# A change to a kernel

A Trainium2 kernel in Tile. Each change is traced through the code before it is run; then its result is given, and at the end why.

## The reference

~~~python
import jax, jax.numpy as jnp
from jax import lax
import numpy as np
D_MODEL = 1024
BATCH = 1
SEQ = 1024
DEPTH = 1
D_RNN = 1024
RNN_HEADS = 16
RNN_HEAD_DIM = D_RNN // RNN_HEADS
CONV_WIDTH = 4
RG_C = 8.0
D_SGU = 1024
SGU_GROUPS = 8
SGU_GROUP_DIM = D_SGU // SGU_GROUPS
CHUNK = 128
IN_COLS = 2 * D_RNN + 2 * D_SGU + 2 * D_MODEL
SPLIT_POINTS = (D_RNN, 2 * D_RNN, 2 * D_RNN + D_SGU, 2 * D_RNN + 2 * D_SGU, 2 * D_RNN + 2 * D_SGU + D_MODEL)
D_FF = -(-8 * D_MODEL // (3 * 256)) * 256
EPS = 1e-6
kernel_name = "hybrid_rglru_chunked_sgu_gated_block"
def rms_norm(x, g):
    xf = x.astype(jnp.float32)
    y = xf * lax.rsqrt(jnp.mean(xf * xf, axis=-1, keepdims=True) + EPS)
    return (y * g.astype(jnp.float32)).astype(x.dtype)
def layer_norm(x, g, b):
    xf = x.astype(jnp.float32)
    mu = jnp.mean(xf, axis=-1, keepdims=True)
    var = jnp.mean(jnp.square(xf - mu), axis=-1, keepdims=True)
    y = (xf - mu) * lax.rsqrt(var + EPS)
    return (y * g.astype(jnp.float32) + b.astype(jnp.float32)).astype(x.dtype)
def causal_depthwise_conv(x, w, b):
    s = x.shape[1]
    xp = jnp.pad(x, ((0, 0), (CONV_WIDTH - 1, 0), (0, 0)))
    y = b
    for k in range(CONV_WIDTH):
        y = y + xp[:, k:k + s, :] * w[k]
    return y
def rg_lru(x, w_a, b_a, w_x, b_x, lam):
    bsz, s, _ = x.shape
    xh = x.reshape(bsz, s, RNN_HEADS, RNN_HEAD_DIM)
    r = jax.nn.sigmoid(jnp.einsum('bshd,hde->bshe', xh, w_a) + b_a).reshape(bsz, s, D_RNN)
    i = jax.nn.sigmoid(jnp.einsum('bshd,hde->bshe', xh, w_x) + b_x).reshape(bsz, s, D_RNN)
    log_a = -RG_C * r.astype(jnp.float32) * jax.nn.softplus(-lam.astype(jnp.float32))
    a = jnp.exp(log_a)
    gated_x = jnp.sqrt(-jnp.expm1(2.0 * log_a)) * (i * x).astype(jnp.float32)
    def combine(c1, c2):
        a1, b1 = c1
        a2, b2 = c2
        return a1 * a2, a2 * b1 + b2
    _, h = lax.associative_scan(combine, (a, gated_x), axis=1)
    return h.astype(x.dtype)
def chunked_sgu(u, v, ln_g, ln_b, w_s, b_s):
    bsz, s, _ = v.shape
    n_chunks = s // CHUNK
    v = layer_norm(v, ln_g, ln_b)
    vc = v.reshape(bsz, n_chunks, CHUNK, SGU_GROUPS, SGU_GROUP_DIM)
    causal = jnp.tril(jnp.ones((CHUNK, CHUNK), dtype=bool))
    w = jnp.where(causal[None], w_s, jnp.zeros_like(w_s))
    mixed = jnp.einsum('gts,bnsgd->bntgd', w, vc) + b_s.T[None, None, :, :, None]
    return u * mixed.reshape(bsz, s, D_SGU)
def setup_inputs(seed: int = 0) -> dict:
    key = jax.random.key(seed)
    ks = jax.random.split(key, 24)
    f32 = jnp.float32
    def nrm(k, shape, scale):
        return jax.random.normal(k, shape, f32) * scale
    a_c = jax.random.uniform(ks[10], (DEPTH, D_RNN), f32, 0.9, 0.999)
    p = a_c ** (1.0 / RG_C)
    rg_lambda = jnp.log(p) - jnp.log1p(-p)
    return {
        "x": nrm(ks[0], (BATCH, SEQ, D_MODEL), 1.0),
        "norm_mix_g": 1.0 + nrm(ks[1], (DEPTH, D_MODEL), 0.02),
        "w_in": nrm(ks[2], (DEPTH, D_MODEL, IN_COLS), D_MODEL ** -0.5),
        "conv_w": nrm(ks[3], (DEPTH, CONV_WIDTH, D_RNN), CONV_WIDTH ** -0.5),
        "conv_b": nrm(ks[4], (DEPTH, D_RNN), 0.01),
        "rg_wa": nrm(ks[5], (DEPTH, RNN_HEADS, RNN_HEAD_DIM, RNN_HEAD_DIM), RNN_HEAD_DIM ** -0.5),
        "rg_ba": nrm(ks[6], (DEPTH, RNN_HEADS, RNN_HEAD_DIM), 0.01),
        "rg_wx": nrm(ks[7], (DEPTH, RNN_HEADS, RNN_HEAD_DIM, RNN_HEAD_DIM), RNN_HEAD_DIM ** -0.5),
        "rg_bx": nrm(ks[8], (DEPTH, RNN_HEADS, RNN_HEAD_DIM), 0.01),
        "rg_lambda": rg_lambda,
        "sgu_ln_g": 1.0 + nrm(ks[11], (DEPTH, D_SGU), 0.02),
        "sgu_ln_b": nrm(ks[12], (DEPTH, D_SGU), 0.01),
        "sgu_ws": nrm(ks[13], (DEPTH, SGU_GROUPS, CHUNK, CHUNK), CHUNK ** -0.5),
        "sgu_bs": 1.0 + nrm(ks[14], (DEPTH, SGU_GROUPS, CHUNK), 0.02),
        "w_proj_a": nrm(ks[15], (DEPTH, D_RNN, D_MODEL), D_RNN ** -0.5),
        "w_proj_b": nrm(ks[16], (DEPTH, D_SGU, D_MODEL), D_SGU ** -0.5),
        "w_out": nrm(ks[17], (DEPTH, D_MODEL, D_MODEL), D_MODEL ** -0.5),
        "norm_ffn_g": 1.0 + nrm(ks[18], (DEPTH, D_MODEL), 0.02),
        "w_gate_up": nrm(ks[19], (DEPTH, D_MODEL, 2 * D_FF), D_MODEL ** -0.5),
        "w_down": nrm(ks[20], (DEPTH, D_FF, D_MODEL), D_FF ** -0.5),
        "norm_final_g": 1.0 + nrm(ks[21], (D_MODEL,), 0.02),
    }
def reference(x, norm_mix_g, w_in, conv_w, conv_b, rg_wa, rg_ba, rg_wx, rg_bx, rg_lambda,
              sgu_ln_g, sgu_ln_b, sgu_ws, sgu_bs, w_proj_a, w_proj_b, w_out,
              norm_ffn_g, w_gate_up, w_down, norm_final_g):
    for l in range(DEPTH):
        h = rms_norm(x, norm_mix_g[l])
        proj = h @ w_in[l]
        rnn_x, rnn_gate, sgu_u, sgu_v, gate_a, gate_b = jnp.split(proj, SPLIT_POINTS, axis=-1)
        rnn_x = causal_depthwise_conv(rnn_x, conv_w[l], conv_b[l])
        y_a = jax.nn.gelu(rnn_gate) * rg_lru(rnn_x, rg_wa[l], rg_ba[l], rg_wx[l], rg_bx[l], rg_lambda[l])
        y_b = chunked_sgu(jax.nn.gelu(sgu_u), jax.nn.gelu(sgu_v), sgu_ln_g[l], sgu_ln_b[l], sgu_ws[l], sgu_bs[l])
        merged = jax.nn.sigmoid(gate_a) * (y_a @ w_proj_a[l]) + jax.nn.sigmoid(gate_b) * (y_b @ w_proj_b[l])
        x = x + merged @ w_out[l]
        h = rms_norm(x, norm_ffn_g[l])
        g, u = jnp.split(h @ w_gate_up[l], 2, axis=-1)
        x = x + (jax.nn.silu(g) * u) @ w_down[l]
    return rms_norm(x, norm_final_g)
_first_inputs = setup_inputs
def setup_inputs(seed=0):
    import zlib
    import numpy as np
    out = dict(_first_inputs(seed))
    spreads = {}
    factors = {'norm_mix_g': 4.09,
     'conv_b': 10.852,
     'rg_ba': 64.0,
     'rg_bx': 64.0,
     'sgu_ln_g': 37.916,
     'sgu_ln_b': 64.0,
     'sgu_bs': 26.892,
     'norm_ffn_g': 15.495,
     'norm_final_g': 7.528}
    for name, (base, spread) in spreads.items():
        noise = np.random.default_rng([zlib.crc32(name.encode()), seed]).standard_normal(out[name].shape)
        drawn = base * np.exp(spread * noise) if base else spread * noise
        out[name] = __import__('jax').numpy.asarray(drawn.astype(out[name].dtype))
    for name, factor in factors.items():
        out[name] = (out[name] * factor).astype(out[name].dtype)
    return out
_narrow_inputs = setup_inputs
def setup_inputs(seed=0):
    out = dict(_narrow_inputs(seed))
    wider = {'conv_b': 3.31,
     'rg_ba': 4.71,
     'rg_bx': 4.9,
     'sgu_ln_g': 3.5,
     'sgu_ln_b': 4.22,
     'sgu_bs': 3.38,
     'norm_final_g': 3.09}
    for name, times in wider.items():
        mean = out[name].mean()
        out[name] = (mean + times * (out[name] - mean)).astype(out[name].dtype)
    return out
_drawn_inputs = setup_inputs
def setup_inputs(seed=0):
    import zlib
    import numpy as np
    out = dict(_drawn_inputs(seed))
    spreads = {}
    factors = {}
    for name, (base, spread) in spreads.items():
        noise = np.random.default_rng([zlib.crc32(name.encode()), seed]).standard_normal(out[name].shape)
        drawn = base * np.exp(spread * noise) if base else spread * noise
        out[name] = __import__('jax').numpy.asarray(drawn.astype(out[name].dtype))
    for name, factor in factors.items():
        out[name] = (out[name] * factor).astype(out[name].dtype)
    return out
~~~

## The kernel

This version passes the check below.

~~~python
from contextlib import ExitStack
import concourse.bass as bass
import concourse.tile as tile
from concourse import mybir
from concourse.masks import make_identity
from concourse._compat import with_exitstack
F32 = mybir.dt.float32
F32R = mybir.dt.float32r
AF = mybir.ActivationFunctionType
ALU = mybir.AluOpType
P = 128
T = 1024
D = 1024
NT = T // P
NK = D // P
HALF = 512
CONV = 4
GROUPS = 8
DFF = 2816
NF = DFF // P
CHUNKS = [(0, 2)] + [(k, 4) for k in range(2, NF, 4)]
NCH = len(CHUNKS)
EPS = 1e-6
RG_C = 8.0
PV = {}
_o = 0
for _name, _n in (("conv_w", 32), ("conv_b", 8), ("ba", 8), ("bx", 8), ("lam", 8), ("ln_g", 8), ("ln_b", 8)):
    PV[_name] = (_o, _o + _n)
    _o += _n
NPV = _o
RNN_X, RNN_GATE, SGU_U, SGU_V, GATE_A, GATE_B = 0, 8, 16, 24, 32, 40
def hs(h):
    return slice(h * HALF, (h + 1) * HALF)
def ts(t):
    return slice(t * P, (t + 1) * P)
@with_exitstack
def block_kernel(ctx: ExitStack, tc: tile.TileContext, a: dict, out: bass.AP):
    nc = tc.nc
    act, dve, pool, pe = nc.scalar, nc.vector, nc.gpsimd, nc.tensor
    const = ctx.enter_context(tc.tile_pool(name="const", bufs=1))
    slots = ctx.enter_context(tc.tile_pool(name="slots", bufs=7))
    wpool = ctx.enter_context(tc.tile_pool(name="wpool", bufs=2))
    psum = ctx.enter_context(tc.tile_pool(name="psum", bufs=8, space=bass.MemoryType.PSUM))
    dram = ctx.enter_context(tc.tile_pool(name="dram", bufs=1, space=bass.MemoryType.DRAM))
    small = ctx.enter_context(tc.tile_pool(name="small", bufs=4))
    def blocks(name):
        return [[dram.tile([P, 4, HALF], F32, name=f"{name}{h}{kh}") for kh in range(2)] for h in range(2)]
    ya_d, yb_d, mb_d = blocks("ya_d"), blocks("yb_d"), blocks("mb_d")
    sga_d = [dram.tile([P, T], F32, name=f"sga_d{f}") for f in range(NK)]
    sgb_d = [dram.tile([P, T], F32, name=f"sgb_d{f}") for f in range(NK)]
    mix_d = [dram.tile([P, GROUPS // 2, T], F32, name=f"mix_d{q}") for q in range(2)]
    ff_d = [dram.tile([P, nk, T], F32, name=f"ff_d{c}") for c, (_, nk) in enumerate(CHUNKS)]
    def ps(name):
        return psum.tile([P, HALF], F32, name=name, tag="ps")
    def slot(name, shape=(P, 4, 2, HALF), dt=F32R):
        return slots.tile(list(shape), dt, name=name, tag="s")
    def split(hi, lo, src, eng=None):
        act.activation(hi, src, AF.Copy)
        (eng or dve).tensor_sub(lo, src, hi.bitcast(F32))
    def mm3(o, lh, ll, rh, rl, start, stop, **kw):
        pe.matmul(o, lh, rh, start=start, stop=False, **kw)
        pe.matmul(o, lh, rl, start=False, stop=False, **kw)
        pe.matmul(o, ll, rh, start=False, stop=stop, **kw)
    clock = [0]
    due = {}
    def later(n, fn):
        due.setdefault(clock[0] + n, []).append(fn)
    def tick():
        clock[0] += 1
        for fn in due.pop(clock[0], []):
            fn()
    loads, queue, where, left, ready = [], [], {}, [], {}
    state = {"load": 0, "next": 0, "limit": 0}
    def enqueue(ld, key, make):
        where[key] = len(queue)
        left[ld] += 1
        queue.append((ld, key, make))
    def new_load(src, nk=4):
        loads.append([src, nk, None])
        left.append(0)
        return len(loads) - 1
    def start_loads():
        while state["load"] < len(loads) and (state["load"] < 2 or left[state["load"] - 2] == 0):
            ld = loads[state["load"]]
            ld[2] = wpool.tile([P, 4, HALF], F32, name=f"wraw{state['load']}", tag="wraw")
            nc.sync.dma_start(ld[2][:, :ld[1]], ld[0])
            state["load"] += 1
    def pump(upto):
        while state["next"] < min(upto, len(queue)):
            start_loads()
            ld, key, make = queue[state["next"]]
            ready[key] = make(loads[ld][2])
            left[ld] -= 1
            state["next"] += 1
        start_loads()
    def weight(key):
        i = where[key]
        pump(i + 1)
        pump(min(i + 1 + AHEAD, state["limit"]))
        return ready[key]
    def allow(n):
        state["limit"] = n
        pump(min(n, state["next"] + 1))
    def split_w(src, name):
        hl = wpool.tile([P, 2, HALF], F32R, name=name, tag="whl", bufs=8)
        split(hl[:, 0], hl[:, 1], src)
        return hl
    def plan_tm(name, src, nk, raws):
        for j in range(raws):
            ld = new_load(src[j], nk)
            for k in range(nk):
                key = (name, j * nk + k)
                enqueue(ld, key, lambda raw, k=k, key=key: split_w(raw[:, k], f"{key[0]}_{key[1]}"))
    LEFT = {"M1": "A11", "M2": "A12", "M3": "S4", "M4": "A22", "M5": "S1", "M6": "S2", "M7": "S3"}
    STEADY = ("M1", "M6", "M2", "M7", "M5", "M4", "M3")
    FIRST = ("M1", "M6", "M5", "M2", "M7", "M4", "M3")
    NORMED = ("M1", "M2", "M6", "M5", "M7", "M4", "M3")
    cur, postponed = {"misc": None}, []
    def plan(names, srcs, order=STEADY):
        lds = [new_load(s) for s in srcs]
        for m in order:
            for name, ld in zip(names, lds):
                def make(raw, name=name, m=m):
                    b11, b21, b12, b22 = (raw[:, i] for i in range(4))
                    if m == "M1":
                        return split_w(b11, f"{name}_b11")
                    if m == "M2":
                        return split_w(b21, f"{name}_b21")
                    if m == "M6":
                        dve.tensor_sub(b11, b12, b11)
                        dve.tensor_sub(b12, b22, b12)
                        ready[(name, "b22")] = split_w(b22, f"{name}_b22")
                        dve.tensor_sub(b22, b22, b11)
                        return split_w(b22, f"{name}_t2")
                    if m == "M7":
                        return split_w(b12, f"{name}_t3")
                    if m == "M5":
                        return split_w(b11, f"{name}_t1")
                    if m == "M4":
                        dve.tensor_sub(b21, b21, b22)
                        return split_w(b21, f"{name}_t4")
                    return ready[(name, "b22")]
                enqueue(ld, (name, m), make)
    def wino(name, ops, c11, c21, c12, c22, c21_dst=None, order=STEADY):
        t, done = {}, set()
        def u(n):
            t[n] = cur["misc"].tile([P, HALF], F32, name=f"{name}_{n}", tag="u", bufs=6)
            return t[n]
        def post(m):
            done.add(m)
            if m == "M1":
                act.activation(u("y1"), t["p1"], AF.Copy)
            elif m == "M2":
                c11(t["p1"])
            elif m == "M6":
                dve.tensor_add(u("u2"), t["y1"], t["p2"])
            elif m == "M7":
                dve.tensor_add(u("u3"), t["y1"], t["p2"])
            elif m == "M4":
                d = t["y1"] if c21_dst is None else c21_dst
                dve.tensor_add(d, t["y1"], t["p2"])
                c21(d)
            elif m == "M3":
                dve.tensor_add(t["u2"], t["u2"], t["p3"])
                c12(t["u2"])
            if m in ("M5", "M7") and {"M5", "M7"} <= done:
                dve.tensor_add(t["u3"], t["u3"], t["p3"])
                c22(t["u3"])
        for m in order:
            w = weight((name, m))
            x = ops[LEFT[m]]
            p = {"M1": "p1", "M2": "p1", "M6": "p2", "M7": "p2", "M4": "p2", "M5": "p3", "M3": "p3"}[m]
            start, stop = m in ("M1", "M6", "M5"), m in ("M2", "M4", "M3")
            if start:
                t[p] = ps(f"{name}_{p}")
            for k in range(4):
                mm3(t[p], w[:, 0, ts(k)], w[:, 1, ts(k)], x[:, k, 0], x[:, k, 1], start and k == 0,
                    stop and k == 3, skip_group_check=True)
            if cur["misc"] is None:
                postponed.append(lambda m=m: post(m))
            else:
                post(m)
            yield
    def run(*gens, hooks=()):
        gens, i = list(gens), 0
        while gens:
            for g in list(gens):
                try:
                    next(g)
                except StopIteration:
                    gens.remove(g)
                    continue
                tick()
                if i < len(hooks) and hooks[i] is not None:
                    hooks[i]()
                i += 1
    def operands(st, name):
        ops = {}
        (a11, a12), (a21, a22) = st
        def put(key, src, ks):
            if key not in ops:
                ops[key] = slot(f"{name}_{key}")
            for k in ks:
                split(ops[key][:, k, 0], ops[key][:, k, 1], src[:, k])
        def s2(ks):
            if "S2" not in ops:
                ops["S2"] = slot(f"{name}_S2")
            for k in ks:
                pool.tensor_sub(a11[:, k], a11[:, k], a21[:, k])
                s = cur["misc"].tile([P, HALF], F32, name=f"{name}_s2{k}", tag="u", bufs=6)
                pool.tensor_sub(s, a22[:, k], a11[:, k])
                split(ops["S2"][:, k, 0], ops["S2"][:, k, 1], s)
                pool.tensor_add(a21[:, k], a21[:, k], a22[:, k])
        def s4(ks):
            for k in ks:
                pool.tensor_sub(a12[:, k], a12[:, k], a22[:, k])
                pool.tensor_add(a12[:, k], a12[:, k], a11[:, k])
        lo, hi = (0, 1), (2, 3)
        def piece(fn, *x):
            return lambda: fn(*x)
        def both(*fns):
            return lambda: [fn() for fn in fns]
        res = [piece(put, "A11", a11, lo + hi), piece(s2, lo), piece(s2, hi)]
        for key, src in (("S1", a21), ("A12", a12), ("S3", a11), ("A22", a22), ("S4", a12)):
            for ks in (lo, hi):
                f = piece(put, key, src, ks)
                res.append(both(f, piece(s4, ks)) if key == "A22" else f)
        return ops, res
    AHEAD = 5
    for hf in range(2):
        plan_tm(f"wv{hf}", a["w_v"][2 * hf:2 * hf + 2], 4, 2)
    plan(["u0", "u1"], [a["w_u"][0], a["w_u"][1]], FIRST)
    IN = ["r0", "u2", "r1", "u3", "r2", "g0", "r3", "g1", "r4", "g2", "r5", "g3", "r6", "g4", "r7", "g5", "g6", "g7"]
    for n in IN:
        plan([n], [a[f"w_{n[0]}"][int(n[1])]])
    for n in "ba":
        plan([f"p{n}0", f"p{n}1"], [a[f"w_p{n}"][0], a[f"w_p{n}"][1]], FIRST)
        for q in (2, 3):
            plan([f"p{n}{q}"], [a[f"w_p{n}"][q]])
    for hf in range(2):
        plan_tm(f"wo{hf}", a["w_out"][2 * hf:2 * hf + 2], 4, 2)
    plan(["f0", "f1"], [a["w_gu"][0], a["w_gu"][1]], NORMED)
    for f in range(2, NF):
        plan([f"f{f}"], [a["w_gu"][f]])
    for c, (k, nk) in enumerate(CHUNKS):
        for hf in range(2):
            plan_tm(f"wd{c}{hf}", [a["w_down"][hf][:, k:k + nk]], nk, 1)
    pv = const.tile([P, NPV], F32, name="pv")
    eps_t = const.tile([P, 1], F32, name="eps_t")
    ident = const.tile([P, P], F32, name="ident")
    dve.memset(eps_t, EPS)
    make_identity(nc, ident)
    act.activation(small.tile([P, 1], F32, name="warm"), eps_t, AF.Sqrt)
    def par(name, f):
        o = PV[name][0] + f
        return pv[:, o:o + 1]
    def rstd_of(var, scale, name):
        s = small.tile([P, 4], F32, name=name, tag="rstd")
        dve.tensor_scalar(s[:, 0:1], var, scale, EPS, ALU.mult, ALU.add)
        act.activation(s[:, 1:2], var, AF.Sqrt, scale=scale, bias=eps_t)
        dve.reciprocal(s[:, 1:2], s[:, 1:2])
        dve.scalar_tensor_tensor(s[:, 2:3], s[:, 0:1], s[:, 1:2], s[:, 1:2], ALU.mult, ALU.mult)
        dve.tensor_scalar(s[:, 2:3], s[:, 2:3], -0.5, 1.5, ALU.mult, ALU.add)
        dve.tensor_mul(s[:, 3:4], s[:, 2:3], s[:, 1:2])
        return s[:, 3:4]
    def normed(dst, src, gain, name, halves=1):
        n = D // halves
        ssq = small.tile([P, 2], F32, name=f"{name}_ssq", tag="ssq")
        cols = [slice(i * n, (i + 1) * n) for i in range(halves)]
        for i, c in enumerate(cols):
            act.activation(dst[:, c], src[:, c], AF.Square, accum_out=ssq[:, i:i + 1])
        if halves == 2:
            dve.tensor_add(ssq[:, 0:1], ssq[:, 0:1], ssq[:, 1:2])
        r = rstd_of(ssq[:, 0:1], 1.0 / D, name)
        for c in cols:
            dve.scalar_tensor_tensor(dst[:, c], src[:, c], r, gain[:, c], ALU.mult, ALU.mult)
            yield c
    def transposed(src, name):
        res = []
        for q in range(2):
            tp = ps(f"{name}_t{q}")
            for j in range(4):
                pe.transpose(tp[:, ts(j)], src[:, ts(4 * q + j)], ident)
            res.append(tp.rearrange("p (j t) -> p j t", j=4))
        return res
    def tm_half(acc, name, A, t, ks, free=False):
        for k in ks:
            w = weight((name, k))
            x = A[t // 4][k // 4][:, k % 4, :, ts(t % 4)]
            mm3(acc, x[:, 0], x[:, 1], w[:, 0], w[:, 1], k == 0, k == NK - 1)
            if free:
                allow(state["limit"] + 1)
    state["limit"] = NK
    H = [[slot(f"h{h}{kh}") for kh in range(2)] for h in range(2)]
    tmp = slot("tmp", (P, 4, D), F32)
    with tc.tile_pool(name="phv", bufs=1) as wk:
        g_mix, hn = tmp[:, 3], tmp[:, 2]
        ws = wk.tile([P, GROUPS, 2, P], F32R, name="ws")
        shift = wk.tile([P, GROUPS, P], F32, name="shift")
        ones = wk.tile([P, P], F32R, name="ones")
        wraw = wk.tile([P, GROUPS, P], F32, name="ws_raw", tag="vn", bufs=2)
        bs_bc = wk.tile([P, GROUPS, P], F32, name="bs_bc", tag="vn", bufs=2)
        v0 = {}
        def x_norm(t):
            xt = tmp[:, t % 2]
            for c in ((slice(0, HALF), slice(HALF, D)) if t == 0 else (slice(0, D),)):
                nc.sync.dma_start(xt[:, c], a["x"][ts(t), c])
            if t == 0:
                nc.sync.dma_start(g_mix, a["norm_mix_g"].to_broadcast([P, D]))
                start_loads()
            if t == 1:
                nc.scalar.dma_start(pv, a["pv"])
                nc.scalar.dma_start(wraw, a["ws"])
                nc.scalar.dma_start(bs_bc, a["sgu_bs"].rearrange("a (g t) -> a g t", g=GROUPS)
                                    .to_broadcast([P, GROUPS, P]))
            for _ in normed(hn, xt, g_mix, f"rx{t}", 2 if t == 0 else 1):
                pass
        def x_fm(t):
            for kh, tp in enumerate(transposed(hn, f"hx{t}")):
                d = H[t // 4][kh][:, :, :, ts(t % 4)]
                split(d[:, :, 0], d[:, :, 1], tp)
        def gelu_v0(t, acc):
            v0[t] = wk.tile([P, HALF], F32, name=f"va{t}")
            act.activation(v0[t], acc, AF.Gelu_apprx_tanh)
        def ws_split():
            pool.affine_select(wraw, wraw, pattern=[[0, GROUPS], [1, P]], compare_op=ALU.is_ge, fill=0.0,
                               base=0, channel_multiplier=-1)
            act.activation(ones, ident, AF.Copy, scale=0.0, bias=1.0)
            split(ws[:, :, 0], ws[:, :, 1], wraw)
        def ws_sums():
            for q in range(2):
                rs = ps(f"rs{q}")
                pe.matmul(rs, ones, ws[:, 4 * q:4 * q + 4, 0], start=True, stop=False)
                pe.matmul(rs, ones, ws[:, 4 * q:4 * q + 4, 1], start=False, stop=True)
                for j in range(4):
                    g = 4 * q + j
                    dve.scalar_tensor_tensor(shift[:, g], rs[:, ts(j)], par("ln_b", g), bs_bc[:, g],
                                             ALU.mult, ALU.add)
        x_norm(0)
        x_fm(0)
        x_norm(1)
        prev = None
        for t in range(NT):
            acc = ps(f"pv0{t}")
            tm_half(acc, "wv0", H, t, range(NK), free=t == NT - 1)
            if t + 1 < NT:
                x_fm(t + 1)
            if t % 2:
                gelu_v0(t - 1, prev)
                gelu_v0(t, acc)
            if t + 2 < NT:
                x_norm(t + 2)
            if t == 2:
                ws_split()
            if t == 4:
                ws_sums()
            prev = acc
            tick()
        ops = {"A11": H[0][0], "A12": H[0][1], "A22": H[1][1], "S3": H[1][0]}
        ops["S1"], ops["S2"] = slot("h_S1"), slot("h_S2")
        def combine(eng, s, s2, x, y, sign, k):
            f = eng.tensor_add if sign > 0 else eng.tensor_sub
            f(s, x[:, k, 0].bitcast(F32), y[:, k, 0].bitcast(F32))
            f(s2, x[:, k, 1].bitcast(F32), y[:, k, 1].bitcast(F32))
            eng.tensor_add(s, s, s2)
        def s1_s2(i):
            k, s, s2 = i // 2, tmp[:, 2, :HALF], tmp[:, 2, HALF:]
            if i % 2 == 0:
                combine(pool, s, s2, H[1][0], H[1][1], 1, k)
                split(ops["S1"][:, k, 0], ops["S1"][:, k, 1], s)
            else:
                pool.tensor_sub(s, s, H[0][0][:, k, 0].bitcast(F32))
                pool.tensor_sub(s, s, H[0][0][:, k, 1].bitcast(F32))
                split(ops["S2"][:, k, 0], ops["S2"][:, k, 1], s)
        v1, stats, vn = {}, {}, {}
        def v_stats(t, acc):
            v1[t] = wk.tile([P, HALF], F32, name=f"vb{t}", tag="vb", bufs=2)
            act.activation(v1[t], acc, AF.Gelu_apprx_tanh)
            st = small.tile([P, 2, 6], F32, name=f"st{t}", tag="bnst")
            dve.bn_stats(st[:, 0], v0[t])
            dve.bn_stats(st[:, 1], v1[t])
            mv = small.tile([P, 2], F32, name=f"mv{t}", tag="bnmv")
            dve.bn_aggr(mv, st)
            stats[t] = mv
        def v_norm(t):
            mv = stats[t]
            r = rstd_of(mv[:, 1:2], 1.0, f"rv{t}")
            for src in (v0[t], v1[t]):
                dve.tensor_scalar(src, src, mv[:, 0:1], r, ALU.subtract, ALU.mult)
        def v_split(t):
            vn[t] = []
            for q, src in enumerate((v0[t], v1[t])):
                x = wk.tile([P, 2, HALF], F32R, name=f"vn{t}{q}", tag="vn", bufs=2)
                split(x[:, 0], x[:, 1], src)
                vn[t].append(x)
        def v_mix(t):
            for q, x in enumerate(vn[t]):
                mx = ps(f"mx{t}{q}")
                mt = wk.tile([P, 4, P], F32, name=f"mt{t}{q}", tag="mt", bufs=2)
                for j in range(4):
                    g = 4 * q + j
                    mm3(mx[:, ts(j)], x[:, 0, ts(j)], x[:, 1, ts(j)], ws[:, g, 0], ws[:, g, 1], True, True)
                for j in range(4):
                    act.activation(mt[:, j], mx[:, ts(j)], AF.Identity, scale=par("ln_g", 4 * q + j))
                pool.tensor_add(mt, mt, shift[:, 4 * q:4 * q + 4])
                nc.sync.dma_start(mix_d[q][:, :, ts(t)], mt)
        for t in range(NT):
            acc = ps(f"pv1{t}")
            if t == 0:
                state["limit"] = 2 * NK
            tm_half(acc, "wv1", H, t, range(NK), free=t == NT - 1)
            if t % 2:
                if t > 1:
                    v_mix(t - 2)
                v_stats(t - 1, prev)
                v_stats(t, acc)
                v_norm(t - 1)
                v_norm(t)
                v_split(t - 1)
            elif t:
                v_mix(t - 2)
                v_split(t - 1)
            s1_s2(t)
            prev = acc
            tick()
        state["limit"] = where[("wo0", NK - 1)] + 1
        res = {}
        def call(n, i):
            return lambda c: res[n][i](c)
        U = {n: wino(n, ops, *(call(n, i) for i in range(4)), order=FIRST) for n in ("u0", "u1")}
        def head(n):
            next(U[n])
            tick()
        head("u0")
        head("u1")
        v_mix(6)
        v_split(7)
        head("u0")
        head("u1")
        v_mix(7)
        head("u0")
        head("u1")
    def new_misc(name):
        cur["pool"] = tc.tile_pool(name=name, bufs=1, side="right")
        cur["misc"] = cur["pool"].__enter__()
    def end_misc():
        cur["pool"].__exit__(None, None, None)
        cur["misc"] = None
    def u_tile(name, tag="u"):
        return cur["misc"].tile([P, HALF], F32, name=name, tag=tag, bufs=6 if tag == "u" else 1)
    def load(dst, src):
        nc.sync.dma_start(dst, src)
    def store(dst, src):
        nc.sync.dma_start(dst, src)
    new_misc("misc1")
    with tc.tile_pool(name="phr", bufs=2) as wk:
        def u_out(q, h, j):
            g = 2 * q + j
            def fn(c):
                if q < 2:
                    m = wk.tile([P, HALF], F32, name=f"mix{g}{h}", tag=("th", "xc")[q])
                else:
                    m = u_tile(f"mix{g}{h}")
                load(m, mix_d[g // 4][:, g % 4, hs(h)])
                act.activation(c, c, AF.Gelu_apprx_tanh)
                y = m if h + j == 0 else c
                dve.tensor_mul(y, m, c)
                store(yb_d[h][g // 4][:, g % 4], y)
            return fn
        def u_outs(q):
            return [u_out(q, *x) for x in ((0, 0), (1, 0), (0, 1), (1, 1))]
        for q in range(2):
            res[f"u{q}"] = u_outs(q)
        for fn in postponed:
            fn()
        postponed.clear()
        ops["S4"] = slot("h_S4")
        def s3_s4(i):
            key, x, y = (("S3", ops["A11"], H[1][0]), ("S4", ops["A12"], ops["S2"]))[i // 4]
            k = i % 4
            s, s2 = (wk.tile([P, HALF], F32, name=f"{key}{n}{k}", tag=n) for n in ("gt0", "gt1"))
            combine(dve if i < 4 else pool, s, s2, x, y, -1, k)
            split(ops[key][:, k, 0], ops[key][:, k, 1], s)
        for i in range(4):
            s3_s4(i)
        run(U["u0"], U["u1"], hooks=[lambda: s3_s4(4), lambda: s3_s4(5), lambda: s3_s4(6), lambda: s3_s4(7)])
        lam = pv[:, slice(*PV["lam"])]
        sp = {n: small.tile([P, 8], F32, name=f"sp_{n}", bufs=1) for n in ("e", "z", "z2", "p", "m", "c4", "c8")}
        act.activation(sp["e"], lam, AF.Abs)
        act.activation(sp["e"], sp["e"], AF.Exp, scale=-1.0)
        dve.tensor_scalar(sp["z"], sp["e"], 2.0, None, ALU.add)
        dve.reciprocal(sp["z"], sp["z"])
        dve.tensor_mul(sp["z"], sp["z"], sp["e"])
        dve.tensor_mul(sp["z2"], sp["z"], sp["z"])
        dve.tensor_scalar(sp["p"], sp["z2"], 1.0 / 17, None, ALU.mult)
        for c in (15, 13, 11, 9, 7, 5, 3):
            dve.scalar_tensor_tensor(sp["p"], sp["p"], 1.0 / c, sp["z2"], ALU.add, ALU.mult)
        dve.scalar_tensor_tensor(sp["p"], sp["p"], 1.0, sp["z"], ALU.add, ALU.mult)
        dve.tensor_scalar(sp["m"], lam, -1.0, 0.0, ALU.mult, ALU.max)
        dve.scalar_tensor_tensor(sp["p"], sp["p"], 2.0, sp["m"], ALU.mult, ALU.add)
        dve.tensor_scalar(sp["c4"], sp["p"], RG_C / 2, None, ALU.mult)
        dve.tensor_scalar(sp["c8"], sp["p"], -RG_C, None, ALU.mult)
        def gate_pair(f):
            kept = []
            def out_(h, d, last=False):
                def fn(c):
                    kept.append((c, d[f][:, hs(h)], h == 0 and d is sga_d))
                    if last:
                        for c, to, in_psum in kept:
                            y = u_tile(f"sg{f}") if in_psum else c
                            act.activation(y, c, AF.Sigmoid)
                            store(to, y)
                return fn
            return wino(f"g{f}", ops, out_(0, sga_d), out_(1, sga_d), out_(0, sgb_d, True), out_(1, sgb_d))
        def rnn_pair(f):
            graw = wk.tile([P, 2, P], F32, name=f"graw{f}", tag="graw", bufs=1)
            load(graw, a["rg_w"][f])
            wg = wk.tile([P, 2, 2, P], F32R, name=f"wg{f}", tag="wg", bufs=1)
            split(wg[:, 0], wg[:, 1], graw)
            xr = wk.tile([P, CONV - 1 + T], F32, name=f"xr{f}", tag="xr", bufs=1)
            pool.memset(xr[:, :CONV - 1], 0.0)
            xc, xs, acc, r, i, q = {}, {}, {}, {}, {}, {}
            gg = wk.tile([P, 2, HALF], F32, name=f"gg{f}", tag="gg", bufs=1)
            pre = {}
            def conv(h, c):
                if h == 0:
                    act.activation(xr[:, CONV - 1:CONV - 1 + HALF], c, AF.Copy)
                o = xc[h] = wk.tile([P, HALF], F32, name=f"xc{f}{h}", tag="xc")
                act.activation(o, c, AF.Identity, scale=par("conv_w", CONV * f + CONV - 1), bias=par("conv_b", f))
                for k in range(CONV - 1):
                    dve.scalar_tensor_tensor(o, xr[:, h * HALF + k:h * HALF + k + HALF],
                                             par("conv_w", CONV * f + k), o, ALU.mult, ALU.add)
                later(1, lambda: parts(h))
                later(4, lambda: gates(h))
            def parts(h):
                xs[h] = wk.tile([P, 2, HALF], F32R, name=f"xs{f}{h}", tag="xs", bufs=1)
                split(xs[h][:, 0], xs[h][:, 1], xc[h])
            def gates(h):
                for n in range(2):
                    acc[h, n] = ps(f"pgt{f}{h}{n}")
                    mm3(acc[h, n], wg[:, 0, n], wg[:, 1, n], xs[h][:, 0], xs[h][:, 1], True, True)
                if h == 1:
                    later(1, sigmoids)
            def sigmoids():
                for h in range(2):
                    for n, d in enumerate((r, i)):
                        d[h] = wk.tile([P, HALF], F32, name=f"gt{f}{h}{n}", tag=f"gt{n}")
                        act.activation(d[h], acc[h, n], AF.Sigmoid, bias=par("bx" if n else "ba", f))
                later(1, decays)
            def decays():
                for h in range(2):
                    q[h] = wk.tile([P, HALF], F32, name=f"th{f}{h}", tag="th")
                    act.activation(q[h], r[h], AF.Tanh, scale=sp["c4"][:, f:f + 1])
                    act.activation(r[h], r[h], AF.Exp, scale=sp["c8"][:, f:f + 1])
                    pool.tensor_mul(i[h], i[h], xc[h])
                later(1, factors)
            def factors():
                for h in range(2):
                    dve.scalar_tensor_tensor(q[h], r[h], 1.0, q[h], ALU.add, ALU.mult)
                    dve.scalar_tensor_tensor(r[h], q[h], 2.0, q[h], ALU.subtract, ALU.mult)
                    pool.tensor_scalar(q[h], q[h], -1.0, 1.0, ALU.mult, ALU.add)
                later(1, roots)
            def roots():
                for h in range(2):
                    act.activation(r[h], r[h], AF.Sqrt, scale=-1.0)
                later(1, scan)
            def scan():
                for h in range(2):
                    dve.tensor_mul(i[h], i[h], r[h])
                    dve.tensor_tensor_scan(xc[h], q[h], i[h], xc[0][:, HALF - 1:] if h else 0.0, ALU.mult, ALU.add)
                    dve.tensor_mul(gg[:, h], gg[:, h], xc[h])
                    store(ya_d[h][f // 4][:, f % 4], gg[:, h])
            def gate(h):
                def fn(c):
                    pre[h] = c
                    if len(pre) == 2:
                        for k in range(2):
                            act.activation(gg[:, k], pre[k], AF.Gelu_apprx_tanh)
                return fn
            return wino(f"r{f}", ops, lambda c: conv(0, c), lambda c: conv(1, c), gate(0), gate(1),
                        c21_dst=xr[:, CONV - 1 + HALF:])
        for n in IN[:IN.index("g5") + 1]:
            k = int(n[1])
            run({"r": rnn_pair, "g": gate_pair, "u": lambda q: wino(f"u{q}", ops, *u_outs(q))}[n[0]](k))
    stg = ctx.enter_context(tc.tile_pool(name="stg", bufs=4))
    def staged(src, name):
        st = [[None, None], [None, None]]
        for kh in range(2):
            for h in range(2):
                st[h][kh] = stg.tile([P, 4, HALF], F32, name=f"{name}{h}{kh}", tag="stg")
                load(st[h][kh], src[h][kh])
        return st
    st = staged(yb_d, "st_b")
    run(gate_pair(6))
    opsb, pieces = operands(st, "yb")
    run(gate_pair(7), hooks=pieces[:7])
    def proj(which, q, ops, d, post, order=STEADY):
        def out_(h, j):
            def fn(c):
                f = 2 * q + j
                g = u_tile(f"s{which}{f}{h}", "sg" if q < 2 else "u")
                load(g, d[f][:, hs(h)])
                dve.tensor_mul(g, g, c)
                post(h, f, g)
            return fn
        return wino(f"p{which}{q}", ops, out_(0, 0), out_(1, 0), out_(0, 1), out_(1, 1), order=order)
    def to_mb(h, f, g):
        store(mb_d[h][f // 4][:, f % 4], g)
    run(proj("b", 0, opsb, sgb_d, to_mb, FIRST), proj("b", 1, opsb, sgb_d, to_mb, FIRST),
        hooks=pieces[7:])
    st = staged(ya_d, "st_a")
    opsa, pieces = operands(st, "ya")
    run(proj("b", 2, opsb, sgb_d, to_mb))
    run(proj("b", 3, opsb, sgb_d, to_mb), hooks=pieces[:7])
    mrg = []
    def to_merged(h, f, g):
        if not mrg:
            mrg.extend(staged(mb_d, "mrg"))
        m = mrg[h][f // 4][:, f % 4]
        dve.tensor_add(m, m, g)
    run(proj("a", 0, opsa, sga_d, to_merged, FIRST), proj("a", 1, opsa, sga_d, to_merged, FIRST),
        hooks=pieces[7:])
    run(proj("a", 2, opsa, sga_d, to_merged))
    A = [[None, None], [None, None]]
    def merged_part(h, kh, ks):
        if A[h][kh] is None:
            A[h][kh] = slot(f"m{h}{kh}")
        for k in ks:
            split(A[h][kh][:, k, 0], A[h][kh][:, k, 1], mrg[h][kh][:, k])
    run(proj("a", 3, opsa, sga_d, to_merged),
        hooks=[lambda: merged_part(0, 0, range(4)), lambda: merged_part(1, 0, range(4)),
               lambda: merged_part(0, 1, (0, 1)), lambda: merged_part(1, 1, (0, 1)),
               lambda: (merged_part(0, 1, (2,)), merged_part(1, 1, (3,))), lambda: merged_part(1, 1, (2,)),
               lambda: merged_part(0, 1, (3,))])
    end_misc()
    X2 = []
    for i in range(4):
        b = stg.tile([P, 2, D], F32, name=f"x2_{i}", tag="stg")
        load(b, a["x"][2 * i * P:(2 * i + 2) * P, :].rearrange("(j p) d -> p j d", p=P))
        X2 += [b[:, 0], b[:, 1]]
    order = [0, 4, 1, 5, 2, 6, 3, 7]
    for i in range(0, NT, 4):
        acc = {t: ps(f"po0{t}") for t in order[i:i + 4]}
        for ks in (range(4), range(4, 8)):
            for t in acc:
                tm_half(acc[t], "wo0", A, t, ks, free=t == order[-1])
                tick()
        for t in acc:
            dve.tensor_add(X2[t][:, hs(0)], X2[t][:, hs(0)], acc[t])
    opsf = {"A11": A[0][0], "A12": A[0][1], "A22": A[1][1], "S3": A[1][0]}
    for n in ("S1", "S2", "S4"):
        opsf[n] = slot(f"f_{n}")
    state["limit"] = where[("wo1", NK - 1)] + 1
    with tc.tile_pool(name="pho", bufs=1, side="right") as wk:
        gain = wk.tile([P, D], F32, name="g_ffn")
        load(gain, a["norm_ffn_g"].to_broadcast([P, D]))
        held = {}
        def temp(n, t):
            return wk.tile([P, 4, P], F32, name=f"{n}_{t}", tag="t", bufs=3)
        def norm2(t):
            hn = held["hn"] = wk.tile([P, D], F32, name=f"hf{t}", tag="hn")
            for _ in normed(hn, X2[t], gain, f"rf{t}"):
                pass
        def fm2(t):
            x1, x2 = transposed(held["hn"], f"h2{t}")
            c = ts(t % 4)
            def put(key, src, eng=None):
                split(opsf[key][:, :, 0, c], opsf[key][:, :, 1, c], src, eng)
            if t < 4:
                put("A11", x1)
                put("A12", x2)
                held["pair"] = (x1, x2)
                return
            a11, a12 = held["pair"]
            t21 = temp("t21", t)
            act.activation(t21, x1, AF.Copy)
            t3 = temp("t3", t)
            dve.tensor_sub(t3, a11, t21)
            dve.tensor_add(t21, t21, x2)
            t2 = temp("t2", t)
            dve.tensor_sub(t2, t21, a11)
            put("S2", t2, pool)
            put("S1", t21, pool)
            dve.tensor_sub(t2, a12, t2)
            put("S3", t3, pool)
            put("A22", x2)
            put("S4", t2, pool)
        pend = None
        for n, t in enumerate(order):
            acc = ps(f"po1{t}")
            tm_half(acc, "wo1", A, t, range(NK), free=n == NT - 1)
            if pend is not None:
                fm2(pend)
            dve.tensor_add(X2[t][:, hs(1)], X2[t][:, hs(1)], acc)
            norm2(t)
            pend = t
            tick()
        state["limit"] = len(queue)
        res.clear()
        U = {n: wino(n, opsf, *(call(n, i) for i in range(4)), order=NORMED) for n in ("f0", "f1")}
        head("f0")
        head("f1")
        fm2(pend)
    new_misc("misc2")
    def ff_outs(f):
        sl, up = {}, {}
        def done(h):
            if h in up and h in sl:
                dve.tensor_mul(up[h], up[h], sl[h])
                c = (f + 2) // 4
                store(ff_d[c][:, f - CHUNKS[c][0], hs(h)], up[h])
        def gate(h):
            def fn(c):
                act.activation(c, c, AF.Silu)
                sl[h] = c
                done(h)
            return fn
        def upf(h):
            def fn(c):
                up[h] = c
                done(h)
            return fn
        return gate(0), gate(1), upf(0), upf(1)
    for f in range(2):
        res[f"f{f}"] = ff_outs(f)
    for fn in postponed:
        fn()
    postponed.clear()
    run(U["f0"], U["f1"])
    for f in range(2, NF - 1):
        run(wino(f"f{f}", opsf, *ff_outs(f)))
    ffp = {}
    def ff_load(c):
        nk = CHUNKS[c][1]
        raw = slot(f"fraw{c}", (P, 4, T), F32)
        load(raw[:, :nk], ff_d[c])
        ffp[c] = (raw, {}, nk)
    def ff_split(c, i):
        raw, y, nk = ffp[c]
        h, k = divmod(i, nk)
        if h > 1:
            return
        if k == 0:
            y[h] = slot(f"fhl{c}{h}")
        split(y[h][:, k, 0], y[h][:, k, 1], raw[:, k, hs(h)])
    run(wino(f"f{NF - 1}", opsf, *ff_outs(NF - 1)),
        hooks=[lambda: ff_load(0), None, None] + [lambda i=i: ff_split(0, i) for i in range(4)])
    end_misc()
    g_fin = None
    for c in range(NCH):
        nk = ffp[c][2]
        last = c == NCH - 1
        y = ffp[c][1]
        if not last:
            ff_load(c + 1)
        else:
            g_fin = slot("g_fin", (P, 4, D), F32)
            load(g_fin[:, 0], a["norm_final_g"].to_broadcast([P, D]))
        order = [(t, hf) for hf in range(2) for t in range(NT)]
        if last:
            order = [(t, hf) for t in range(NT) for hf in range(2)]
        for n, (t, hf) in enumerate(order):
            acc = ps(f"pd{c}{t}{hf}")
            for k in range(nk):
                x, w = y[t // 4][:, k, :, ts(t % 4)], weight((f"wd{c}{hf}", k))
                mm3(acc, x[:, 0], x[:, 1], w[:, 0], w[:, 1], k == 0, k == nk - 1)
            dve.tensor_add(X2[t][:, hs(hf)], X2[t][:, hs(hf)], acc)
            tick()
            if not last and n >= 4:
                ff_split(c + 1, n - 4)
            if last:
                o = g_fin[:, 1 + t % 3]
                if hf == 0:
                    ssq = small.tile([P, 2], F32, name=f"ro{t}_ssq", tag="ssq")
                act.activation(o[:, hs(hf)], X2[t][:, hs(hf)], AF.Square, accum_out=ssq[:, hf:hf + 1])
                if hf == 1:
                    dve.tensor_add(ssq[:, 0:1], ssq[:, 0:1], ssq[:, 1:2])
                    r = rstd_of(ssq[:, 0:1], 1.0 / D, f"ro{t}")
                    for cs in ((hs(0), hs(1)) if t == NT - 1 else (slice(0, D),)):
                        dve.scalar_tensor_tensor(o[:, cs], X2[t][:, cs], r, g_fin[:, 0, cs], ALU.mult, ALU.mult)
                        nc.sync.dma_start(out[ts(t), cs], o[:, cs])
def _layout(inputs):
    import numpy as np
    f = {k: np.ascontiguousarray(np.asarray(v)) for k, v in inputs.items()}
    def pairs(w, first, second):
        b = w.reshape(2, 4, P, -1, P).transpose(3, 2, 0, 1, 4)
        return np.stack([b[first], b[second]], axis=2).reshape(len(first), P, 4, HALF)
    def tm(w):
        return w.reshape(2, 4, P, 2, HALF).transpose(3, 0, 2, 1, 4).reshape(4, P, 4, HALF)
    def ch(v):
        return v.reshape(-1, P).T
    w_in = f["w_in"][0]
    n8, even = np.arange(NK), np.arange(0, NK, 2)
    ff = np.arange(NF)
    arrays = {
        "x": f["x"][0],
        "w_r": pairs(w_in, RNN_X + n8, RNN_GATE + n8),
        "w_u": pairs(w_in, SGU_U + even, SGU_U + 1 + even),
        "w_g": pairs(w_in, GATE_A + n8, GATE_B + n8),
        "w_v": tm(w_in[:, SGU_V * P:(SGU_V + 8) * P]),
        "w_pa": pairs(f["w_proj_a"][0], even, even + 1),
        "w_pb": pairs(f["w_proj_b"][0], even, even + 1),
        "w_out": tm(f["w_out"][0]),
        "w_gu": pairs(f["w_gate_up"][0], ff, NF + ff),
        "w_down": f["w_down"][0].reshape(NF, P, 2, HALF).transpose(2, 1, 0, 3),
        "norm_mix_g": f["norm_mix_g"][:1],
        "norm_ffn_g": f["norm_ffn_g"][:1],
        "norm_final_g": f["norm_final_g"][None],
        "sgu_bs": f["sgu_bs"].reshape(1, -1),
        "ws": f["sgu_ws"][0].transpose(2, 0, 1),
    }
    conv = f["conv_w"][0].reshape(CONV, NK, P).transpose(2, 1, 0).reshape(P, CONV * NK)
    arrays["pv"] = np.concatenate(
        [conv] + [ch(f[n][0].reshape(-1)) for n in ("conv_b", "rg_ba", "rg_bx", "rg_lambda", "sgu_ln_g", "sgu_ln_b")],
        axis=1)
    rg = np.zeros((NK, 2, 64, 2, 2, 64), np.float32)
    for n, name in enumerate(("rg_wa", "rg_wx")):
        w = f[name][0].reshape(NK, 2, 64, 64)
        for h in range(2):
            rg[:, h, :, n, h, :] = w[:, h]
    arrays["rg_w"] = rg.reshape(NK, P, 2, P)
    return {k: np.ascontiguousarray(v) for k, v in arrays.items()}
def kernel(**inputs):
    import numpy as _np
    import concourse.bacc as _bacc
    import concourse.tile as _tile
    from concourse import mybir as _mybir
    from concourse.bass_utils import run_bass_kernel_spmd as _run
    nc = _bacc.Bacc("TRN2", target_bir_lowering=False, num_devices=1)
    arrays, aps = {}, {}
    for name, v in _layout(inputs).items():
        arrays[f"in_{name}_dram"] = v
        aps[name] = nc.dram_tensor(f"in_{name}_dram", v.shape, _mybir.dt.from_np(v.dtype), kind="ExternalInput").ap()
    o = nc.dram_tensor("out_dram", (T, D), _mybir.dt.from_np(_np.dtype("float32")), kind="ExternalOutput").ap()
    with _tile.TileContext(nc) as tc:
        block_kernel(tc, aps, o)
    r = _run(nc, [arrays], core_ids=[0])
    return r.results[0]["out_dram"].reshape(1, T, D)
~~~

## The check

Each version is built for the chip and then run in the instruction-level simulator with its race detector on. The run must end, and the outputs must be finite and agree with the reference within bounds. A version can fail by a data race, a semaphore race, a deadlock, NaN or inf, wrong values, a read of memory that it has not written, or a refusal by the build. The simulator fills memory that was never written with NaN and refuses most reads of bytes that still belong to an earlier tile. Tile gives a tile its slot at its first write; tiles of one tag take their slots in the order in which the code first writes them, while other ready work may be reordered; a deadlock over slots is found when the kernel is built.

## Change 1, to the kernel above

~~~diff
--- before.py
+++ after.py
@@ -113,7 +113,7 @@
                 enqueue(ld, key, lambda raw, k=k, key=key: split_w(raw[:, k], f"{key[0]}_{key[1]}"))
     LEFT = {"M1": "A11", "M2": "A12", "M3": "S4", "M4": "A22", "M5": "S1", "M6": "S2", "M7": "S3"}
     STEADY = ("M1", "M6", "M2", "M7", "M5", "M4", "M3")
-    FIRST = ("M1", "M6", "M5", "M2", "M7", "M4", "M3")
+    FIRST = ("M1", "M5", "M6", "M2", "M7", "M4", "M3")
     NORMED = ("M1", "M2", "M6", "M5", "M7", "M4", "M3")
     cur, postponed = {"misc": None}, []
     def plan(names, srcs, order=STEADY):
@@ -126,9 +126,11 @@
                         return split_w(b11, f"{name}_b11")
                     if m == "M2":
                         return split_w(b21, f"{name}_b21")
-                    if m == "M6":
+                    if m in ("M5", "M6") and (name, "t1") not in ready:
+                        ready[(name, "t1")] = True
                         dve.tensor_sub(b11, b12, b11)
                         dve.tensor_sub(b12, b22, b12)
+                    if m == "M6":
                         ready[(name, "b22")] = split_w(b22, f"{name}_b22")
                         dve.tensor_sub(b22, b22, b11)
                         return split_w(b22, f"{name}_t2")
@@ -202,29 +204,24 @@
                 ops[key] = slot(f"{name}_{key}")
             for k in ks:
                 split(ops[key][:, k, 0], ops[key][:, k, 1], src[:, k])
-        def s2(ks):
-            if "S2" not in ops:
-                ops["S2"] = slot(f"{name}_S2")
-            for k in ks:
-                pool.tensor_sub(a11[:, k], a11[:, k], a21[:, k])
-                s = cur["misc"].tile([P, HALF], F32, name=f"{name}_s2{k}", tag="u", bufs=6)
-                pool.tensor_sub(s, a22[:, k], a11[:, k])
-                split(ops["S2"][:, k, 0], ops["S2"][:, k, 1], s)
-                pool.tensor_add(a21[:, k], a21[:, k], a22[:, k])
-        def s4(ks):
-            for k in ks:
-                pool.tensor_sub(a12[:, k], a12[:, k], a22[:, k])
-                pool.tensor_add(a12[:, k], a12[:, k], a11[:, k])
+        def each(eng, fn, o, x, y):
+            for k in range(4):
+                getattr(eng, fn)(o[:, k], x[:, k], y[:, k])
         lo, hi = (0, 1), (2, 3)
-        def piece(fn, *x):
-            return lambda: fn(*x)
-        def both(*fns):
-            return lambda: [fn() for fn in fns]
-        res = [piece(put, "A11", a11, lo + hi), piece(s2, lo), piece(s2, hi)]
-        for key, src in (("S1", a21), ("A12", a12), ("S3", a11), ("A22", a22), ("S4", a12)):
-            for ks in (lo, hi):
-                f = piece(put, key, src, ks)
-                res.append(both(f, piece(s4, ks)) if key == "A22" else f)
+        res = [lambda: (put("A11", a11, lo + hi), each(pool, "tensor_sub", a11, a11, a21)),
+               lambda: (put("A22", a22, lo + hi), each(pool, "tensor_add", a21, a21, a22)),
+               None,
+               lambda: put("A12", a12, lo),
+               lambda: put("A12", a12, hi),
+               lambda: put("S1", a21, lo),
+               lambda: (put("S1", a21, hi), each(dve, "tensor_sub", a22, a22, a11)),
+               lambda: (put("S2", a22, lo), each(pool, "tensor_sub", a12, a12, a22)),
+               lambda: put("S2", a22, hi),
+               lambda: put("S3", a11, lo),
+               lambda: put("S3", a11, hi),
+               None,
+               lambda: put("S4", a12, lo),
+               lambda: put("S4", a12, hi)]
         return ops, res
     AHEAD = 5
     for hf in range(2):
~~~

### Trace

1. Hunks.
- Hunk 1: `FIRST` swaps M5 and M6. It touches the plan and `wino` order of u0/u1, pb0/pb1, pa0/pa1, the tags `whl` (8), `ps` (8), `u` (6), and the three `head` pairs.
- Hunk 2: the two subtractions on b11 and b12 run at the first of M5/M6, with the marker `ready[(name, "t1")]`.
- Hunk 3: `operands` is rewritten with a new order of first writes in tag `s` (7 slots), in-place sums on `stg` tiles, and 14 pieces, two of them None. The `u` temporary is gone.

2. Weights in the new FIRST order. M1 splits b11. M5 sets b11 = b12−b11 and b12 = b22−b12, then splits b11 as t1. M6 skips the guarded block, splits b22, sets b22 = b22−t1 and splits it as t2. M2 splits b21, M7 splits b12, M4 splits b21−t2, M3 returns b22. These equal the old values. Under STEADY and NORMED, M6 comes first, runs the block, and M5 skips it. Does the key "t1" collide? Other keys are M1..M7, "b22" and integers, so it does not.

3. Tag `whl` for a pair. First writes: b11×2 (1,2), t1×2 (3,4), then b22, t2, b22, t2 (5–8), b21×2 (9,10), t3 (11,12), t4 (13,14), next plan 15 onward. Tiles 5 and 7 live until M3. `weight` pumps to i+6. At the first M1 (i=0), items 0..5 give 8 tiles. At i=1, item 6 is tile 9 and takes tile 1's slot, whose M1 matmuls are already traced. From then on each step traces one product and adds one tile. At i=9 the next plan's first tile is written: live are two b22, the t3 in use, two t4 and the new tiles. At i=10 its M6 adds two, giving 2+2+1+2 = 7, then 8 at i=11 with one t4 freed. Within 8 slots.

4. `post` in the new order. M1: y1 = p1. M5: done = {M1,M5}, nothing emitted. M6: u2 = y1+p2. M2: c11(p1). M7: p2 = M6+M7, u3 = y1+p2, then `{"M5", "M7"} <= done` adds p3 = M5. M4 and M3 are unchanged. M3 accumulates on p3 after that read, and Tile orders the write after it.

5. Heads for u0/u1. Three pairs run M1, M5, M6, needing A11, S1, S2; S1 and S2 are written by `s1_s2` in the wv1 loop. Postponed posts run in order M1, M1, M5, M5, M6, M6. p1 still holds M1 alone and p2 holds M6 alone, since M2 and M7 come later. Six PSUM tiles are held, as before; `v_mix(7)` runs with four held. Next come M2, M2 (hooks 4, 5), M7, M7 (hooks 6, 7), unchanged from the old tail.

6. Values in `operands`. Piece 0 puts A11, then a11 = A11−A21 = S3. Piece 1 puts A22, then a21 = A21+A22 = S1, traced after a11's subtraction read a21. Piece 6 sets a22 = A22−S3 = A22+A21−A11 = S2, after A22's put and a21's sum. Piece 7 sets a12 = A12−S2 = S4, after A12 was put in pieces 3, 4. The old S4 was A12−A22+S3, the same value. All operands are fp32 SBUF tiles starting at partition 0, legal for GpSimd and VectorE.

7. Hooks against use. `run` calls hook i after yield i. pieces[:7] leave A11, A22, A12, S1 written. In the pair run: i=0 q0 M1, piece 7 (S2 lo); i=1 q1 M1, piece 8 (S2 hi); i=2, 3 M5 (S1), pieces 9, 10 (S3); i=4 M6 needs S2, complete; i=5 piece 12, i=6 piece 13 (S4); M2 at 6, 7; M7 at 8, 9 needs S3; M4 needs A22; M3 at 12, 13 needs S4. Every key exists and is fully written before its first read.

8. Tag `s` before `gate_pair(7)`. H takes four slots, `tmp` one, h_S1 and h_S2 two. h_S4 takes the slot of `tmp` after its last use. All seven are held by ops until g7's products read them. g7 runs STEADY, so the releases are: i=0 A11, i=1 S2, i=2 A12, i=3 S3, i=4 S1, i=5 A22, i=6 S4. Is H[1][0] still read elsewhere? It is S3, last read at M7.

9. New first writes during g7. Piece 0 after M1: yb_A11, slot freed by M1. Piece 1 after M6: yb_A22, freed by M6. Piece 3 after M7: yb_A12, with four freed and two taken. Piece 5: yb_S1, with six freed. Later S2, S3, S4 take the last three after g7's M3. Every first write is traced after the matmuls that free a slot, so no ScalarE split waits on a later-traced product.

10. The second use, over `proj("b", 3)`. opsb's seven slots are freed in the same STEADY order and ya's pieces follow the pattern of step 9. `staged(ya_d, "st_a")` needs the four `stg` slots of st_b, whose last reads are pieces 8, 10, 13 and 6, all traced earlier. `staged(mb_d, "mrg")` is called at the first `to_merged`. That is c11 of pa0 at M2, i=6, inside the post, before the hook at i=6 (piece 13, `put("S4", a12, hi)`).

11. Does that close a cycle? In the old code c11 also fell at i=6, with piece 12 = S4 hi? The old list has 3+10 = 13 pieces, indices 0..12, so pieces[7:] has six hooks, and S4 hi ran at i=5, before c11. The new list has seven hooks, and S4 hi now follows c11. The mrg loads run in order [0][0], [1][0], [0][1], [1][1], and st_a's a12 is not released until piece 13.

12. Which slots are free at c11? a11 (after piece 10), a21 (after piece 6) and a22 (after piece 8) are free. The first three mrg loads get slots, and the fourth, mrg[1][1], waits for a12. `to_merged(0, 0, g)` adds into mrg[0][0], which has a slot, so VectorE proceeds. Piece 13 needs ScalarE and VectorE only, ops["S4"] already has its slot from piece 12, and a12 was finished by GpSimd in piece 7. It uses no DMA and no `sg` tile. So a12 is released and the fourth load goes. Sync-queue loads traced behind it (q1's `sg` tile, `wraw`) are at most delayed, and their readers are traced after piece 13. Weight pumps traced before piece 13 read raws whose loads were issued before the mrg loads. With slots taken from the free pool, no cycle forms.

13. Tag `u`. Per wino there are y1, u2, u3, six for a pair, as in the old code. Removing the s2 temporary only lowers demand, and no explicit wait went with it.

14. Weighing. Values match, operands are complete before use, and slot demand fits. The riskiest new access is the fourth mrg load waiting on `put("S4", a12, hi)`; it is closed by `m = mrg[h][f // 4][:, f % 4]`, which at h=0, f=0 touches only the first-loaded tile. A build-time deadlock there or in `whl` is the residual risk. The forecast is a pass.

Verdict before the run: it passes the check (chance of passing: 80 in 100).

### Result

The version passed the check.

## Why change 1 passed

A near version gave wrong values:

~~~text
output 0 (1, 1024, 1024): relative error 1.187e+00 (under 2e-2 is asked for); farthest at (0, 659, 404): -15.972744941711426 for 32.64723205566406
~~~

From that version to this one:

~~~diff
--- before.py
+++ after.py
@@ -127,7 +127,9 @@
                     if m == "M2":
                         return split_w(b21, f"{name}_b21")
-                    if m == "M6":
+                    if m in ("M5", "M6") and (name, "t1") not in ready:
+                        ready[(name, "t1")] = True
                         dve.tensor_sub(b11, b12, b11)
                         dve.tensor_sub(b12, b22, b12)
+                    if m == "M6":
                         ready[(name, "b22")] = split_w(b22, f"{name}_b22")
                         dve.tensor_sub(b22, b22, b11)
~~~

The rule comes from the code: M5 multiplies S1 by `split_w(b11, f"{name}_t1")`, and b11 holds t1 = B12−B11 only after `dve.tensor_sub(b11, b12, b11)` has been traced on the raw tile. In the earlier kernel that subtraction stood under `if m == "M6":`, and all three orders put M6 before M5, which protected it. The new `FIRST` puts M5 second and M6 third. The guard `if m in ("M5", "M6") and (name, "t1") not in ready:` runs both subtractions once, at whichever of M5 and M6 is queued first, so t1, t2, t3 and t4 keep their old values under all three orders.

The near version has the new `FIRST` without the guard. M5 there splits the untouched B11, so `p3` holds S1·B11. Both `c22` (u3 + p3) and `c12` (u2 + p3 after M3) are wrong for u0, u1, pb0, pb1, pa0 and pa1. Every byte read was written and Tile orders the accesses, so the values stay finite, and `w_out` spreads the error over all columns. That fits the message: relative error 1.187e+00, -15.97 for 32.65. The message names no instruction, so the tie rests on the diff. The fault is arithmetic and would give the same wrong product on a chip (not run).

The trace in hindsight. Step 2 decided it: M5 runs the guarded subtractions before splitting b11 as t1.

Step 3 has three false counts. "each step traces one product and adds one tile": at i=7 and i=8 the pumped items are the M3 entries, which return `ready[(name, "b22")]` and add none. "then 8 at i=11": two b22, one t4, and the next plan's b11, b22, t2 and b21 make 7. "At the first M1 (i=0), items 0..5 give 8 tiles" holds for the pb and pa pairs only: for u0 and u1 the eight `allow` calls in the last `tm_half` over `wv1` pump items 0..7, ten tiles, before the first M1 is traced, so tiles 9 and 10 wait on matmuls traced after them, as they did in the earlier kernel.

Step 12 rested on slots coming from a free pool. The result settles step 14's doubts: the build found no deadlock over `stg` or `whl`.

To carry over. When the order of products changes and their weights are formed in place on one raw tile, replay each `make` branch in the new order, and in the unchanged orders, and check that every split reads the tile after the subtraction it needs and that the subtraction runs exactly once.
